# A change to a kernel

A Trainium2 kernel in raw Bass. Each change is traced through the code before it is run; then its result is given, and at the end why.

## The inputs

From the reference program:

~~~python
D_MODEL = 1024
BATCH = 1
SEQ = 256
DEPTH = 2
N_EVEN = (DEPTH + 1) // 2
N_ODD = DEPTH // 2
EPS = 1e-6
GM_GROUPS = 4
GM_CH = D_MODEL // 8
GM_WIDTH = GM_GROUPS * GM_CH
GM_CHUNK = 128
POOL_WINDOWS = (2, 4, 8, 16)
POOL_GROUPS = len(POOL_WINDOWS)
POOL_CH = D_MODEL // 8
POOL_WIDTH = POOL_GROUPS * POOL_CH
POOL_MAXW = max(POOL_WINDOWS)
EVEN_IN = 2 * GM_WIDTH + POOL_WIDTH
EVEN_MIX = GM_WIDTH + POOL_WIDTH
DA_HEADS = D_MODEL // 128
DA_QK_DIM = 64
DA_V_DIM = 2 * DA_QK_DIM
DA_Q_WIDTH = DA_HEADS * 2 * DA_QK_DIM
DA_V_WIDTH = DA_HEADS * DA_V_DIM
ODD_IN = 2 * DA_Q_WIDTH + DA_V_WIDTH
Q_BLOCK = 128
ROPE_THETA = 10000.0
PEER_HEADS = 8
PEER_NKEYS = 128
PEER_EXPERTS = PEER_NKEYS * PEER_NKEYS
PEER_QDIM = 256
PEER_HALF = PEER_QDIM // 2
PEER_TOPK = 16
PEER_TOKEN_BLOCK = 128
DEPTH_2 = 1
N_MEM = 256
D_MIX = D_MODEL
HEAD_DIM = 64
RET_WIDTH = D_MIX // 2
RWKV_WIDTH = D_MIX - RET_WIDTH
RET_HEADS = RET_WIDTH // HEAD_DIM
RWKV_HEADS = RWKV_WIDTH // HEAD_DIM
def setup_inputs(seed=0):
    out = dict(first_inputs(seed))
    for name, value in second_inputs(seed + 1).items():
        if name != "x":
            out[name + "_2"] = value
    return out
def setup_inputs(seed=0):
    import zlib
    import numpy as np
    out = dict(_drawn_inputs(seed))
    spreads = {}
    factors = {'norm_mix': 3.981,
     'norm_ffn': 3.41,
     'ev_g_v': 8.0,
     'ev_b_s': 7.454,
     'ev_pool_scale': 6.049,
     'od_lam_q1': 8.0,
     'od_g_sub': 7.06,
     'ret_gn_w_2': 2.876,
     'ret_gn_b_2': 7.042,
     'rwkv_w_up_2': 8.0,
     'rwkv_a0_2': 3.865,
     'rwkv_a_up_2': 3.745,
     'rwkv_k_k_2': 3.352,
     'rwkv_k_a_2': 2.755,
     'rwkv_gn_w_2': 3.26,
     'rwkv_gn_b_2': 7.379,
     'norm_xattn_2': 8.0,
     'norm_mem_2': 7.089,
     'norm_mlp_2': 5.928}
    for name, (base, spread) in spreads.items():
        noise = np.random.default_rng([zlib.crc32(name.encode()), seed]).standard_normal(out[name].shape)
        drawn = base * np.exp(spread * noise) if base else spread * noise
        out[name] = __import__('jax').numpy.asarray(drawn.astype(out[name].dtype))
    for name, factor in factors.items():
        out[name] = (out[name] * factor).astype(out[name].dtype)
    return out
~~~

## The kernel

This version passes the check below. Parts that the changes do not touch are left out, as marked.

~~~python
import math
import numpy as np
import concourse.bass as bass
from concourse import mybir
F32 = mybir.dt.float32
F32R = mybir.dt.float32r
I32 = mybir.dt.int32
U32 = mybir.dt.uint32
ALU = mybir.AluOpType
ACT = mybir.ActivationFunctionType
AX_X = mybir.AxisListType.X
P = 128
D = 1024
KB = D // P
T = 256
TT = T // P
BANK = 512
RING = 4
HEADS, TOPK, KEYS = 8, 16, 128
# ... lines 20 to 22 left out
LAM_INIT = 0.8 - 0.6 * math.exp(-0.3)
# ... lines 24 to 33 left out
    rot = np.zeros((P, P), np.float32)
# ... lines 35 to 50 left out
    at = 0
# ... lines 52 to 75 left out
    before, upto = row < column, row <= column
# ... lines 77 to 86 left out
        self.sem = nc.alloc_semaphore(name)
        self.base = 0
    def at(self, n):
        return n + self.base
    def close(self, raised):
        self.base += raised
class Chain:
    def __init__(self, signal, engine):
        self.steps, self.engine, self.n = signal, engine, 0
# ... lines 96 to 107 left out
        self.at = sb("pick_at", [P, TT, 2, TOPK], U32)
        self.at_f = sb("pick_at_f", [P, TT, 2, TOPK])
        self.sums = sums
# ... lines 111 to 137 left out
        self.scratch = over("scratch", [P, 2 * KB * T], F32, h_at)
# ... lines 139 to 151 left out
        self.squares = sb("squares", [P, 2, T])
        self.kept = sb("kept", [P, 16 * T])
# ... lines 154 to 158 left out
        self.zeros = self.kept[:, 3 * D:4 * D]
# ... lines 160 to 163 left out
        self.gain = sb("gain", [P, 4, KB])
        self.trig = sb("trig", [P, 4, T])
        self.pick = Picks(sb, self.kept[:, 3 * D + RING * P:4 * D].rearrange("p (t a b) -> p t a b", t=TT, a=TOPK))
        self.banks = nc.alloc_psum_tensor("bank", [P, 8 * BANK], F32)
        self.bank = [self.banks[:, i * BANK:(i + 1) * BANK] for i in range(8)]
# ... lines 169 to 171 left out
    def sig(self, name):
        if name not in self.flags:
            self.flags[name] = Signal(self.nc, name)
        return self.flags[name]
    def c(self, name):
        a, b = CONST[name]
        return self.const[:, a:b]
    def col(self, name, n=None):
        a, b = COLS[name]
        return self.cols[:, a:b] if n is None else self.cols[:, a + n:a + n + 1]
    def keep_warm(self, count, bank=7):
        for _ in range(count):
            self.nc.tensor.matmul(self.bank[bank][:], self.c("zeros"), self.const[:, 0:BANK], start=True, stop=True)
# ... lines 185 to 237 left out
    def square(self, act, src, n, ready=None):
        squared, added = self.sig("squared"), self.sig("squares_added")
# ... lines 240 to 245 left out
        squared, added = self.sig("squared"), self.sig("squares_added")
# ... lines 247 to 252 left out
    def sum_squares(self, pe):
        squared, added, summed = self.sig("squared"), self.sig("squares_added"), self.sig("square_sums")
        sums = self.bank[4][:, 0:T]
        pe.wait_ge(added.sem, added.at(KB - 2))
        self.nc.tensor.matmul(sums, self.c("ones"), self.work[:, T:2 * T], start=True, stop=False)
        pe.wait_ge(squared.sem, squared.at(KB))
        self.nc.tensor.matmul(sums, self.c("ones"), self.squares[:, 1, :], start=False, stop=True).then_inc(summed.sem, 1)
    def prepare_root(self):
        self.nc.scalar.preload_act_table_set(ROOT_TABLE)
    def take_root(self, act, root):
        summed, logged = self.sig("square_sums"), self.sig("root_logged")
        act.wait_ge(summed.sem, summed.at(1))
        self.nc.scalar.activation(root, self.bank[4][:, 0:T], ACT.Ln, bias=self.c("eps"), scale=1.0 / D).then_inc(logged.sem, 1)
        act.wait_ge(logged.sem, logged.at(1))
        return self.nc.scalar.activation(root, root, ACT.Exp, scale=-0.5)
# ... lines 268 to 270 left out
    def square_apart(self, act, parts, src, n, ready=None):
        squared = self.sig("squared")
# ... lines 273 to 276 left out
        squared, summed = self.sig("squared"), self.sig("square_sums")
        for n in range(KB):
            pe.wait_ge(squared.sem, squared.at(n + 1))
            mm = self.nc.tensor.matmul(self.bank[4][:, 0:T], self.c("ones"), parts[:, n, :], start=(n == 0), stop=(n == KB - 1))
# ... lines 281 to 291 left out
    def linear(self, engine, take, groups=1, rhs=None, loads=(), aside=None, per_tile=1, norm=None, squares=None, root=None, aside_act=None, issue=None, halves=None, first=None):
        nc, sig = self.nc, self.sig
# ... lines 294 to 303 left out
            def _(sp):
                for dst, name in loads:
                    sp.dma_start(dst, self.dram[name]).then_inc(loaded.sem, 16)
                self.stream(sp, seg, k)
                if loads:
                    sp.wait_ge(loaded.sem, loaded.at(16 * len(loads)))
# ... lines 310 to 472 left out
    def copy_to(self, dst, func=ACT.Identity, offset=0):
# ... lines 474 to 483 left out
        for dst, name in pairs:
# ... lines 485 to 507 left out
    nc, sig = core.nc, core.sig
    step, weighed = sig("mod_step"), sig("mod_weighed")
# ... lines 510 to 512 left out
        part = mod[:, first:last]
        link(nc.vector.tensor_tensor(part, part, core.col("ada_b")[:, first:last], ALU.add))
    def gain(layer, which, name):
        scale = core.mod[:, layer, (3 * which + 1) * KB:(3 * which + 2) * KB]
# ... lines 517 to 525 left out
        block = modulation_block(core, n)
# ... lines 527 to 558 left out
CLEARINGS = 4
def clear_table(core, eng, layer):
    cleared, zeros = core.sig("table_cleared"), core.zeros.unsqueeze(1).to_broadcast([P, P * P // D // CLEARINGS, D])
    table = core.table[layer].rearrange("(p c n w) o -> c p n (w o)", p=P, c=CLEARINGS, w=D)
    eng.wait_ge(core.sig("zeros_made").sem, layer + 1)
    for c in range(CLEARINGS):
        eng.dma_start(table[c], zeros).then_inc(cleared.sem, 16)
class MemoryProjection:
    def __init__(self, core):
        self.core = core
        self.seg, k = core.take_segment()
        self.following = core.segments[k + 1]
        self.used, self.kept = core.sig("tiles_used"), core.sig("memory_kept")
# ... lines 572 to 590 left out
        core = self.core
# ... lines 592 to 601 left out
        core = self.core
# ... lines 603 to 606 left out
    nc, sig = core.nc, core.sig
# ... lines 608 to 639 left out
        def _(pool):
            nc.gpsimd.memset(core.zeros, 0.0).then_inc(sig("zeros_made").sem, 1)
        @block.tensor
        def _(pe):
            pe.wait_ge(tables.sem, 16)
            core.sum_parts(pe, view(core.scratch, 0, KB, T))
            core.keep_warm(12)
        @block.vector
        def _(dve):
            nc.vector.memset(core.scratch[:, 9 * T:9 * T + 1], 0.0).then_inc(sig("bank_free").sem, RING)
            nc.vector.memset(core.scratch[:, 10 * T:10 * T + 1], 0.0).then_inc(sig("tiles_used").sem, RING)
            dve.wait_ge(silu_kept.sem, 1)
            dve.wait_ge(cols_loaded.sem, 16)
            for n, _ in enumerate(modulations(core, dve, range(0, FIRST_MODS))):
                if n == 12:
                    core.first_parts(dve, "lows")
    core.close_parts_root()
    sig("bank_free").close(RING)
def angle_parts(core):
    A = core.arena
    return (A[:, 8192:8192 + 2 * T].bitcast(I32), view(A, 8704, 2, T), A[:, 9216:9216 + T], view(A, 9472, 4, T))
def angles(core, dve, loads):
    nc, loaded, step = core.nc, core.sig("small_loaded"), core.sig("mod_step")
# ... lines 663 to 690 left out
def transposes(core, pe, src, dst_banks, raised):
    for n, block in enumerate(src):
        mm = core.nc.tensor.transpose(dst_banks[n // 4][:, (n % 4) * P:(n % 4 + 1) * P], block, core.c("ident"))
        if n % 4 == 3 or n == len(src) - 1:
            mm.then_inc(raised.sem, 1)
def token_major(core, jobs, aside=None):
    nc, sig = core.nc, core.sig
    turned, kept = sig("turned"), sig("turned_kept")
    groups = []
    for src, dst in jobs:
# ... lines 701 to 706 left out
        def _(pe):
            for n, (src, dst, t, b) in enumerate(groups):
                if n >= 4:
                    pe.wait_ge(kept.sem, kept.at(n - 3))
                transposes(core, pe, [src[:, b + i, t * P:(t + 1) * P] for i in range(4)], [core.bank[n % 4]], turned)
        @block.scalar
        def _(act):
            for n, (src, dst, t, b) in enumerate(groups):
                act.wait_ge(turned.sem, turned.at(n + 1))
                nc.scalar.activation(dst[:, t, b * P:(b + 4) * P], core.bank[n % 4][:], ACT.Identity).then_inc(kept.sem, 1)
        if aside is not None:
            @block.vector
            def _(dve):
                for _ in aside(dve):
                    pass
# ... lines 722 to 724 left out
    nc, sig, A = core.nc, core.sig, core.arena
    proj = view(A, 2048, 12, T)
# ... lines 727 to 729 left out
    centred, squares, tokens = view(A, 5120, 4, T), view(A, 6144, 4, T), view(A, 7168, 2, 4 * P)
    spatial, bias = view(A, 8192, 4, P), view(A, 8704, 4, P)
# ... lines 732 to 734 left out
    step, loaded = sig("dve_step"), sig("small_loaded")
# ... lines 736 to 739 left out
    root = core.work[:, 0:T]
    with nc.Block() as block:
        @block.sync
        def _(sp):
            n[0] = core.load(sp, [(spatial, "ev_w_s"), (bias, "ev_b_s"), (inv_count, "inv_count"),
                                    (w_pool, "ev_w_pool"), (mask, "even_mask")])
            for q in range(4, 6):
                load_modulations(core, sp, q)
# ... lines 748 to 751 left out
                mm = nc.tensor.matmul(mean, core.c("ones"), v[:, g, :], start=(g == 0), stop=(g == 3))
# ... lines 753 to 756 left out
                mm = nc.tensor.matmul(var, core.c("ones"), squares[:, g, :], start=(g == 0), stop=(g == 3))
# ... lines 758 to 760 left out
        def _(act):
            nc.scalar.activation(v, v, ACT.Gelu).then_inc(gelus.sem, 1)
            nc.scalar.activation(u, u, ACT.Gelu)
            clear_table(core, act, 0)
            act.wait_ge(vars_.sem, vars_.at(1))
            nc.scalar.activation(root, var, ACT.Sqrt, bias=core.c("eps"), scale=1.0 / 512).then_inc(rooted.sem, 1)
# ... lines 767 to 796 left out
    token_major(core, [(centred, tokens)], aside=lambda dve: modulations(core, dve, range(30, 34)))
    mixed, pools = sig("spatial_mixed"), sig("pool_mixed")
# ... lines 799 to 821 left out
        def _(act):
            for g in range(4):
                act.wait_ge(pools.sem, pools.at(g + 1))
                nc.scalar.activation(cat[:, 4 + g, :], core.bank[4 + g][:, 0:T], ACT.Identity, scale=core.col("ev_pool_scale", g))
# ... lines 826 to 837 left out
    nc, sig, A = core.nc, core.sig, core.arena
# ... lines 839 to 846 left out
    scored, kept = sig("keys_scored"), sig("key_scores_kept")
# ... lines 848 to 860 left out
        def _(act):
            for g in range(TT * 4):
                act.wait_ge(scored.sem, scored.at(g + 1))
                nc.scalar.activation(core.arena[:, SCORES_AT + g * BANK:SCORES_AT + (g + 1) * BANK], core.bank[g % 4][:], ACT.Identity) \
                    .then_inc(kept.sem, 1)
            core.first_parts(act, "high")
            if turning:
                nc.scalar.activation(core.trig[:], angle_parts(core)[3], ACT.Sin)
        @block.vector
        def _(dve):
            core.first_parts(dve, "lows")
# ... lines 872 to 881 left out
    sums = lambda n: b.sums[:, n].rearrange("p a b -> p (a b)")
# ... lines 883 to 957 left out
def load_gates(core, sp, layer, n):
    slot = n % RING
    if n >= RING:
        weighed = core.sig("acts_weighed")
# ... lines 962 to 969 left out
def peer_scores(core, layer):
    nc, sig = core.nc, core.sig
    used, free, step, picked = sig("tiles_used"), sig("bank_free"), sig("dve_step"), sig("experts_picked")
    exped, gated, turned, cleared = sig("gates_exped"), sig("gates_ready"), sig("turned"), sig("table_cleared")
# ... lines 974 to 983 left out
        def _(sp):
            if layer == 0:
                for n in range(EARLY_MODS, EARLY_MODS + 2):
                    load_later_modulation(core, sp, n)
            core.stream(sp, seg, k)
# ... lines 989 to 1018 left out
        def _(pool):
            pool.wait_ge(cleared.sem, 16 * CLEARINGS * (layer + 1))
            scatter_gates(core, pool, layer, range(SCATTERED_EARLY))
# ... lines 1022 to 1056 left out
def peer_weigh(core, layer):
    nc, sig, b = core.nc, core.sig, core.pick
    seconds, firsts, spread, taken = (sig(n) for n in ("seconds_ready", "firsts_ready", "gates_spread", "gates_taken"))
# ... lines 1060 to 1069 left out
    with nc.Block() as block:
        @block.gpsimd
        def _(pool):
            scatter_gates(core, pool, layer, range(SCATTERED_EARLY, HEADS))
        @block.sync
        def _(sp):
            sp.wait_ge(scattered.sem, scattered.at(16 * TOPK * HEADS))
            for n in range(RING):
                load_gates(core, sp, layer, n)
# ... lines 1079 to 1105 left out
        def _(act):
# ... lines 1107 to 1116 left out
            for g in range(groups):
                act.wait_ge(distant.sem, distant.at(g + 1))
                nc.scalar.activation(group(hot_first, g), group(hot_first, g), ACT.Relu, bias=core.c("ones")[:, 0:1],
                                     scale=-1.0).then_inc(firsts.sem, 1)
# ... lines 1121 to 1123 left out
        def _(dve):
# ... lines 1125 to 1132 left out
            def multiply(g):
                dve.wait_ge(spread.sem, spread.at(g + 2))
                part = acts[:, :, P + 4 * g:P + 4 * g + 8]
# ... lines 1136 to 1151 left out
def peer_output(core, layer):
    nc, sig = core.nc, core.sig
    used, summed, rounded, split = sig("tiles_used"), sig("experts_summed"), sig("act_rounded"), sig("act_split")
    early, late, turned = sig("early_tokens_kept"), sig("late_tokens_kept"), sig("turned")
    kept = sig("x_kept")
# ... lines 1157 to 1160 left out
    tokens = view(core.arena, 0, TT, D)
    out = [core.bank[4 + n] for n in range(2 * TT)]
    halves = [slice(h * BANK, (h + 1) * BANK) for h in range(2)]
    squares = view(core.arena, 4096, KB, T)
    weighed = sig("acts_weighed")
    mem_loaded, mem_squared, mem_added, mem_summed, mem_logged = (
        sig(n) for n in ("mem_loaded", "mem_squared", "mem_added", "mem_summed", "mem_logged"))
    mem_total = core.work[:, T:2 * T]
    with nc.Block() as block:
# ... lines 1170 to 1203 left out
                nc.tensor.matmul(core.bank[0][:, 0:T], core.c("ones"), mem_total, start=True, stop=True).then_inc(mem_summed.sem, 1)
# ... lines 1205 to 1235 left out
                nc.scalar.activation(mem_total, core.bank[0][:, 0:T], ACT.Ln, bias=core.c("eps"), scale=1.0 / D).then_inc(mem_logged.sem, 1)
# ... lines 1237 to 1248 left out
        def _(dve):
# ... lines 1250 to 1270 left out
            for h in range(2):
                if h == 0:
                    dve.wait_ge(summed.sem, summed.at(3))
                else:
                    dve.wait_ge(used.sem, seg.first + RING + P)
                nc.vector.tensor_copy(tokens[:, 1, halves[h]], out[2 + h][:]).then_inc(late.sem, 1)
            for d in range(KB):
                if d % 2 == 0:
                    dve.wait_ge(turned.sem, turned.at(d // 2 + 1))
                core.add_to_x(lambda n: core.mod[:, layer, 5 * KB + n:5 * KB + n + 1])(
                    d, core.bank[d // 2][:, (d % 2) * T:(d % 2 + 1) * T]).then_inc(kept.sem, 1)
# ... lines 1282 to 1298 left out
def rope(core, src, dst, pairs, cos, sin, clearing=False, memory=None):
    nc, sig = core.nc, core.sig
    swapped, taken, straight = sig("halves_swapped"), sig("halves_taken"), sig("straight_ready")
    step = sig("dve_step")
    two = [P, 2, T]
    cosb, sinb = (a.unsqueeze(1).to_broadcast(two) for a in (cos, sin))
    side = core.scratch[:, 0:4 * BANK].rearrange("p (b n t) -> p b n t", b=4, n=2)
    with nc.Block() as block:
        @block.tensor
        def _(pe):
            for n in range(pairs):
                if n >= 4:
                    pe.wait_ge(taken.sem, taken.at(n - 3))
                nc.tensor.matmul(core.bank[n % 4][:], core.c("rot"), src[:, 2 * n:2 * n + 2, :], start=True, stop=True) \
                    .then_inc(swapped.sem, 1)
# ... lines 1314 to 1319 left out
            def _(sp):
                memory.load(sp, 0)
            @block.scalar
            def _(act):
                memory.high(act, 3)
                memory.keep(act, 0)
        if clearing:
            @block.scalar
            def _(act):
                clear_table(core, act, 1)
        @block.gpsimd
        def _(pool):
            if clearing:
                nc.gpsimd.memset(core.zeros, 0.0).then_inc(sig("zeros_made").sem, 1)
            for n in range(pairs):
                nc.gpsimd.tensor_tensor(dst[:, 2 * n:2 * n + 2, :], src[:, 2 * n:2 * n + 2, :], cosb, ALU.mult) \
                    .then_inc(straight.sem, 1)
        @block.vector
        def _(dve):
            link = Chain(step, dve)
            for n in range(pairs):
                dve.wait_ge(swapped.sem, swapped.at(n + 1))
                i = nc.vector.tensor_tensor(side[:, n % 4], core.bank[n % 4][:].rearrange("p (n t) -> p n t", n=2), sinb, ALU.mult)
                i.then_inc(taken.sem, 1)
                dve.wait_ge(taken.sem, taken.at(n + 1))
                dve.wait_ge(straight.sem, straight.at(n + 1))
                part = dst[:, 2 * n:2 * n + 2, :]
# ... lines 1347 to 1351 left out
def block_rms(core, src, blocks, ones, count, eps, squares, root, centre=None, memory=None, tiles=(), highs=(), lows=()):
    nc, sig = core.nc, core.sig
    step, meaned, squared, summed, logged = (sig(n) for n in ("dve_step", "mean_ready", "squared", "square_sums", "logged"))
# ... lines 1355 to 1357 left out
    with nc.Block() as block:
        @block.tensor
        def _(pe):
            if centre is not None:
                for n in range(banks):
                    nc.tensor.matmul(core.bank[n][:], core.c(ones), src_f[:, n * BANK:(n + 1) * BANK], start=True, stop=True) \
                        .then_inc(meaned.sem, 1)
            for n in range(banks):
                pe.wait_ge(squared.sem, squared.at(n + 1))
                nc.tensor.matmul(core.bank[4 + n][:], core.c(ones), squares_f[:, n * BANK:(n + 1) * BANK], start=True, stop=True) \
                    .then_inc(summed.sem, 1)
            if memory is None:
                core.keep_warm(banks + 1, bank=3)
# ... lines 1371 to 1374 left out
            def _(sp):
                memory.load(sp, *tiles)
        @block.scalar
        def _(act):
            core.prepare_root()
            if memory is not None:
                memory.high(act, *highs)
            for n in range(banks):
                act.wait_ge(summed.sem, summed.at(n + 1))
                nc.scalar.activation(root_f[:, n * BANK:(n + 1) * BANK], core.bank[4 + n][:], ACT.Ln, bias=eps,
                                     scale=1.0 / count).then_inc(logged.sem, 1)
            act.wait_ge(logged.sem, logged.at(banks))
            nc.scalar.activation(root_f, root_f, ACT.Exp, scale=-0.5)
# ... lines 1388 to 1390 left out
        def _(dve):
            link = Chain(step, dve)
            for n in range(banks):
                part = slice(n * BANK, (n + 1) * BANK)
                if centre is not None:
                    dve.wait_ge(meaned.sem, meaned.at(n + 1))
                    link(nc.vector.scalar_tensor_tensor(out=flat(centre)[:, part], in0=core.bank[n][:], scalar=-1.0 / count,
                                                        in1=src_f[:, part], op0=ALU.mult, op1=ALU.add))
                    nc.vector.tensor_tensor(squares_f[:, part], flat(centre)[:, part], flat(centre)[:, part], ALU.mult) \
                        .then_inc(squared.sem, 1)
                else:
                    nc.vector.tensor_tensor(squares_f[:, part], src_f[:, part], src_f[:, part], ALU.mult).then_inc(squared.sem, 1)
# ... lines 1403 to 1407 left out
    for s in (squared, summed, logged):
        s.close(banks)
def odd_mixer(core):
    nc, sig, A = core.nc, core.sig, core.arena
    proj, turned, tokens, o = view(A, 0, 24, T), view(A, 6144, 16, T), view(A, 10240, 2, 8 * P), view(A, 12288, 8, T)
    squares, root = view(A, 14336, 8, T), view(A, 16384, 8, T)
    mask = A[:, 18432:18432 + 384]
    probs = A[:, 18816:18816 + 2 * 768].rearrange("p (b m k) -> p b m k", b=2, m=2)
    combined, combined_T = view(A, 20352, 2, 384), view(A, 21120, 2, 384)
    lam = A[:, 21888:21888 + 256].rearrange("p (n d) -> p n d", n=4)
    peak, total, minus_lam = A[:, 22144:22152], A[:, 22152:22160], A[:, 22160:22164]
    product, gain = A[:, 22164:22164 + 64], A[:, 22228:22229]
    def every_second(dve, blocks):
        for _ in modulations(core, dve, blocks):
            yield
            yield
    def loads(act, blocks):
        for n in blocks:
            yield
            load_later_modulation(core, act, n)
            yield
# ... lines 1429 to 1462 stand in the diff
    span = (slice(0, P), slice(P, 3 * P))
    with nc.Block() as block:
        @block.tensor
        def _(pe):
            def scores(h):
                if h >= 2:
                    pe.wait_ge(scored_taken.sem, scored_taken.at(h - 1))
                for m in range(2):
                    half = slice(64 * m, 64 * m + 64)
                    for i in range(2):
# ... lines 1473 to 1478 stand in the diff
                if h + 2 < HEADS:
                    scores(h + 2)
# ... lines 1481 to 1486 stand in the diff
                    mm = nc.tensor.transpose(flips[:, at * P:(at + 1) * P], w[:, c * P:(c + 1) * P], core.c("ident"))
                mm.then_inc(flipped.sem, 1)
                pe.wait_ge(kept.sem, kept.at(h + 1))
                if h >= 2:
                    pe.wait_ge(mixed_taken.sem, mixed_taken.at(h - 1))
                out = core.bank[6 + h % 2]
                v = tokens[:, :, h * P:(h + 1) * P]
# ... lines 1494 to 1499 stand in the diff
            def peaks(h):
                dve.wait_ge(scored.sem, scored.at(h + 1))
                if h >= 2:
                    dve.wait_ge(weighed.sem, weighed.at(h - 1))
                s = probs[:, h % 2]
                for m in range(2):
                    i = nc.vector.scalar_tensor_tensor(out=s[:, m], in0=core.bank[2 * (h % 2) + m][:, 0:384], scalar=0.125,
                                                       in1=mask, op0=ALU.mult, op1=ALU.add)
                i.then_inc(scored_taken.sem, 1)
                dve.wait_ge(scored_taken.sem, scored_taken.at(h + 1))
                mine = peak[:, 4 * (h % 2):4 * (h % 2) + 4]
                nc.vector.tensor_reduce(mine[:, 0:2], s[:, :, 0:P], AX_X, ALU.max)
# ... lines 1512 to 1520 stand in the diff
                link(nc.vector.reciprocal(mine, mine))
                for i in range(2):
                    j = nc.vector.tensor_tensor(sums(h, 1, i), sums(h, 1, i), minus_lam[:, 3:4], ALU.mult)
                link(j)
                for i in range(2):
                    j = nc.vector.tensor_scalar(s[:, 1, span[i]], s[:, 1, span[i]], sums(h, 1, i), None, ALU.mult)
                link(j)
                if h >= 2:
                    dve.wait_ge(flipped.sem, flipped.at(h - 1))
                for i in range(2):
# ... lines 1531 to 1559 stand in the diff
    core.linear("vector", halves=o, first=scaled, take=core.add_to_x(lambda n: core.mod[:, 1, n + 2 * KB:n + 2 * KB + 1]), squares=core.x, root=core.work[:, 0:T],
                aside=lambda dve: every_second(dve, range(ODD_BY, 2 * MODS)),
                issue=lambda act: loads(act, range(ODD_BY + 2, 2 * MODS)))
def norm_in_place(core, gain):
    nc, kept = core.nc, core.sig("x_kept")
    root, squares = core.work[:, 0:T], view(core.arena, 4096, KB, T)
    with nc.Block() as block:
        @block.vector
        def _(dve):
            for k in range(KB):
                nc.vector.scalar_tensor_tensor(out=core.x[:, k, :], in0=core.x[:, k, :], scalar=core.col(gain, k), in1=root,
                                               op0=ALU.mult, op1=ALU.mult).then_inc(kept.sem, 1)
        @block.scalar
        def _(act):
            core.prepare_root()
            for k in range(KB):
                core.square_apart(act, squares, core.x, k, kept)
            core.take_root(act, root)
        @block.tensor
        def _(pe):
            core.keep_warm(1)
            core.sum_parts(pe, squares)
            core.keep_warm(ROOT_IDLE)
    kept.close(KB)
    core.close_parts_root()
def second_projection(core):
    nc, sig = core.nc, core.sig
    multiplied, rounded = sig("mem_scaled"), sig("mem_rounded")
    scaled, gain, root = view(core.arena, 14592, KB, T), core.col("norm_mem_2"), core.work[:, T:2 * T]
    def on_vector(dve):
        for c in range(KB):
            nc.vector.scalar_tensor_tensor(out=scaled[:, c, :], in0=core.mem[:, c, :], scalar=gain[:, c:c + 1], in1=root,
# ... lines 1592 to 1597 left out
    def on_scalar(act):
        for c in range(KB):
            yield
            act.wait_ge(multiplied.sem, multiplied.at(c + 1))
            nc.scalar.activation(core.mem_high[:, c, :], scaled[:, c, :], ACT.Identity).then_inc(rounded.sem, 1)
# ... lines 1603 to 1608 left out
def scaled_and_shifted(core, dst, src, gain, bias):
    for b in range(4):
        i = core.nc.vector.tensor_scalar(dst[:, b, :], src[:, b, :], core.col(gain, b), core.col(bias, b), ALU.mult, ALU.add)
    return i
def retention(core, memory):
    nc, sig, A = core.nc, core.sig, core.arena
    proj, turned, tokens = view(A, 0, 31, T), view(A, 10496, 8, T), view(A, 12544, 2, 4 * P)
    decay, scores = view(A, 13568, 8, 3 * P), view(A, 16640, 8, 3 * P)
    y, cat = view(A, 19712, 4, T), view(A, 20736, 8, T)
    rope(core, proj[:, 0:8], turned, 4, core.trig[:, 3, :], core.trig[:, 2, :], memory=memory)
    token_major(core, [(proj[:, 8:12], tokens)])
    scored, decayed, mixed, loaded = sig("heads_scored"), sig("heads_weighed"), sig("heads_mixed"), sig("small_loaded")
    differ, scaled, shift = sig("shift_differences"), sig("shifts_scaled"), view(A, 22784, 15, T)
    on_pool = range(8, 15)
    mu = lambda b: core.col("rwkv_mu_2", b) if b < 14 else core.col("rwkv_mu_tail")[0:32]
    rows = lambda x, b: x[0:P if b < 14 else 32, b, :]
    p = proj[:, 16:31]
# ... lines 1626 to 1628 left out
    with nc.Block() as block:
        @block.sync
        def _(sp):
            n[0] = core.load(sp, [(A[:, 13568:13568 + 8 * 384], "decay")] + later)
            memory.load(sp, 1, 2)
        @block.gpsimd
        def _(pool):
            pool.wait_ge(differ.sem, differ.at(4))
            for b in on_pool:
                i = nc.gpsimd.tensor_scalar(rows(shift, b), rows(shift, b), mu(b), None, ALU.mult)
            i.then_inc(scaled.sem, 1)
            pool.wait_ge(scaled.sem, scaled.at(1))
            for b in on_pool:
                nc.gpsimd.tensor_tensor(rows(p, b), rows(p, b), rows(shift, b), ALU.add)
        @block.tensor
        def _(pe):
            for h in range(8):
# ... lines 1646 to 1652 left out
                nc.tensor.matmul(core.bank[h % 4][:, T:3 * P], k[:, P:T], q[:, P:T], start=True, stop=True).then_inc(scored.sem, 1)
            for h in range(8):
# ... lines 1655 to 1661 left out
                nc.tensor.matmul(out[:, P:T], tokens[:, 1, h * 64:(h + 1) * 64], scores[:, h, T:3 * P], start=False, stop=True,
                                 skip_group_check=True).then_inc(mixed.sem, 1)
        @block.vector
        def _(dve):
# ... lines 1666 to 1671 left out
            for h in range(8):
                nc.vector.scalar_tensor_tensor(out=rows(p, h), in0=rows(shift, h), scalar=mu(h), in1=rows(p, h),
                                               op0=ALU.mult, op1=ALU.add)
                dve.wait_ge(scored.sem, scored.at(h + 1))
# ... lines 1676 to 1679 left out
        def _(act):
            memory.high(act, 4)
            memory.keep(act, 1, 2)
            memory.high(act, 5)
            for b in range(4):
                act.wait_ge(mixed.sem, mixed.at(2 * b + 2))
                nc.scalar.activation(y[:, b, :], core.bank[4 + b][:, 0:T], ACT.Identity)
# ... lines 1687 to 1691 left out
    centred, squares, root = view(A, 13568, 4, T), view(A, 14592, 4, T), view(A, 15616, 4, T)
    block_rms(core, y, 4, "half_ones", 64, core.c("eps_ret"), squares, root, centre=centred, memory=memory, tiles=(3,),
              highs=(6,), lows=(5, 6))
    gated, step = sig("gate_activated"), sig("dve_step")
    with nc.Block() as block:
        @block.sync
        def _(sp):
            memory.load(sp, 4)
        @block.tensor
        def _(pe):
            memory.multiply(pe, 4)
        @block.scalar
        def _(act):
            nc.scalar.activation(squares, proj[:, 12:16], ACT.Silu).then_inc(gated.sem, 1)
            memory.keep(act, 4)
            memory.high(act, 7)
        @block.vector
        def _(dve):
            link = Chain(step, dve)
            link(nc.vector.tensor_tensor(centred, centred, root, ALU.mult))
            link(scaled_and_shifted(core, centred, centred, "ret_gn_w_2", "ret_gn_b_2"))
            dve.wait_ge(gated.sem, gated.at(1))
            nc.vector.tensor_tensor(cat[:, 0:4], centred, squares, ALU.mult)
            step.used = link.n
    step.close(step.used)
    gated.close(1)
def rwkv(core, memory):
    nc, sig, A = core.nc, core.sig, core.arena
    proj, cat = view(A, 0, 31, T), view(A, 20736, 8, T)
    step = sig("dve_step")
# ... lines 1722 to 1727 left out
    sig_w, a, gate, kk, squares, norm = area(0), area(2), area(3), area(4), area(5), area(6)
    hidden, sums = sig("hidden_ready"), sig("low_rank_ready")
# ... lines 1730 to 1744 left out
        def _(sp):
            memory.load(sp, 5)
# ... lines 1747 to 1760 left out
        def _(dve):
            for b in range(4):
                nc.vector.tensor_scalar(kk[:, b, :], k[:, b, :], core.col("rwkv_k_k_2", b), None, ALU.mult)
            memory.low(dve, 7, 8)
    hidden.close(1)
    sums.close(4)
    squared, summed, bounded, logged, rooted = (sig(x) for x in (
# ... lines 1768 to 1772 left out
    with nc.Block() as block:
        @block.sync
        def _(sp):
            cols[0] = core.load(sp, [(reset, "reset")])
            memory.load(sp, 6, 7, 8)
# ... lines 1778 to 1798 left out
        def _(pe):
            pe.wait_ge(squared.sem, squared.at(1))
            for i in range(2):
                mm = nc.tensor.matmul(core.bank[i][:], core.c("half_ones"), flat(squares)[:, i * BANK:(i + 1) * BANK], start=True, stop=True)
            mm.then_inc(summed.sem, 1)
            memory.multiply(pe, 6, 7, 8)
        @block.scalar
        def _(act):
            core.prepare_root()
            memory.high(act, 9)
            for i in range(2):
                part = flat(norm)[:, i * BANK:(i + 1) * BANK]
# ... lines 1811 to 1827 left out
    exped = sig("decays_exped")
    with nc.Block() as block:
        @block.sync
        def _(sp):
            memory.load(sp, 9, 10, 11)
        @block.tensor
        def _(pe):
            memory.multiply(pe, 9, 10, 11)
# ... lines 1836 to 1856 left out
        def _(act):
            act.wait_ge(exped.sem, exped.at(1))
            for dst, src, scale in ((upto, decay_sum, 1.0), (before, before, 1.0), (inverse, decay_sum, -1.0), (rest, rest, 1.0)):
                nc.scalar.activation(dst, src, ACT.Exp, scale=scale).then_inc(exped.sem, 1)
            memory.high(act, 12)
            for n in (9, 10, 11):
                memory.keep(act, n)
                memory.high(act, n + 4)
# ... lines 1865 to 1881 left out
    def tile(t):
# ... lines 1883 to 1901 left out
            def _(dve):
                for n, (_, _, dst, which) in enumerate(kinds):
                    for g in range(2):
                        dve.wait_ge(full.sem, full.at(2 * n + g + 1))
                        nc.vector.tensor_tensor(dst[:, g:8:2, :], half4(2 * n + g), mask(which), ALU.mult)
            @block.gpsimd
            def _(pool):
                for g in range(8):
                    nc.gpsimd.tensor_copy(inv[:, g, :], eye2)
                    nc.gpsimd.tensor_copy(inv_T[:, g, :], eye2)
# ... lines 1912 to 1945 left out
        with nc.Block() as block:
# ... lines 1947 to 1992 left out
            def _(dve):
# ... lines 1994 to 2006 left out
                for c in range(2):
                    dve.wait_ge(full.sem, full.at(6 + c))
                    sums = core.bank[5 + c][:].rearrange("p (o n k) -> p o n k", o=2, n=4)
# ... lines 2010 to 2017 left out
    part = lambda h: slice(64 * (h % 2), 64 * (h % 2) + 64)
# ... lines 2019 to 2053 left out
        def _(pe):
            for i in range(2):
                mm = nc.tensor.matmul(core.bank[i][:], core.c("half_ones"), flat(bonus_terms)[:, i * BANK:(i + 1) * BANK],
                                      start=True, stop=True)
            mm.then_inc(full.sem, 1)
            memory.multiply(pe, 14, 15)
        @block.sync
        def _(sp):
            memory.load(sp, 14, 15)
        @block.scalar
        def _(act):
            memory.keep(act, 14, 15)
# ... lines 2066 to 2279 left out
        def _(dve):
            for k in range(KB):
                nc.vector.scalar_tensor_tensor(out=core.x[:, k, :], in0=core.x[:, k, :], scalar=gain[:, k:k + 1], in1=root,
                                               op0=ALU.mult, op1=ALU.mult).then_inc(scaled.sem, 1)
        @block.sync
        def _(sp):
            for k in range(0, KB, 2):
                sp.wait_ge(scaled.sem, scaled.at(k + 2))
                sp.dma_start(out[:, k:k + 2, :], core.x[:, k:k + 2, :]).then_inc(stored.sem, 16)
            sp.wait_ge(stored.sem, 16 * (KB // 2))
# ... lines 2290 to 2313 left out
~~~

## The check

Each version is built for the chip and then run in the instruction-level simulator with its race detector on. The run must end, and the outputs must be finite and agree with the reference within bounds. A version can fail by a data race, a semaphore race, a deadlock, NaN or inf, wrong values, a read of memory that it has not written, or a refusal by the build. The simulator fills memory that was never written with NaN and refuses most reads of bytes that still belong to an earlier tile.

## Change 1, to the kernel above

~~~diff
--- before.py
+++ after.py
@@ -1429,34 +1429,70 @@
     core.linear("scalar", core.copy_to(proj), loads=[(mask, "attn_mask"), (lam, "od_lam")], norm=mixer_norm(core, 1),
                 aside=lambda dve: every_second(dve, range(MIXED_BY, ODD_BY)),
                 issue=lambda act: loads(act, range(MIXED_BY + 2, ODD_BY + 2)))
-    rope(core, proj[:, 0:16], turned, 8, core.trig[:, 1, :], core.trig[:, 0, :], clearing=True)
-    token_major(core, [(proj[:, 16:24], tokens)])
-    step, act_step = sig("dve_step"), sig("lam_exped")
+    step, exped_lam, lam_summed = sig("dve_step"), sig("lam_exped"), sig("lam_summed")
+    swapped, taken, straight = sig("halves_swapped"), sig("halves_taken"), sig("straight_ready")
+    flipped, kept = sig("turned"), sig("turned_kept")
+    cosb, sinb = (core.trig[:, i, :].unsqueeze(1).to_broadcast([P, 2, T]) for i in (1, 0))
+    side = core.scratch[:, 0:4 * BANK].rearrange("p (b n t) -> p b n t", b=4, n=2)
+    quarters = [(t, b) for t in range(TT) for b in (0, 4)]
     with nc.Block() as block:
         @block.tensor
         def _(pe):
-            core.keep_warm(3)
+            def swap(n):
+                if n >= 4:
+                    pe.wait_ge(taken.sem, taken.at(n - 3))
+                nc.tensor.matmul(core.bank[n % 4][:], core.c("rot"), proj[:, 2 * n:2 * n + 2, :], start=True, stop=True) \
+                    .then_inc(swapped.sem, 1)
+            for n in range(4):
+                swap(n)
+            for n, (t, b) in enumerate(quarters):
+                transposes(core, pe, [proj[:, 16 + b + i, t * P:(t + 1) * P] for i in range(4)], [core.bank[4 + n]], flipped)
+                swap(4 + n)
+        @block.gpsimd
+        def _(pool):
+            nc.gpsimd.memset(core.zeros, 0.0).then_inc(sig("zeros_made").sem, 1)
+            for n in range(8):
+                nc.gpsimd.tensor_tensor(turned[:, 2 * n:2 * n + 2, :], proj[:, 2 * n:2 * n + 2, :], cosb, ALU.mult) \
+                    .then_inc(straight.sem, 1)
+        @block.scalar
+        def _(act):
+            clear_table(core, act, 1)
+            core.prepare_root()
+            act.wait_ge(lam_summed.sem, lam_summed.at(1))
+            nc.scalar.activation(minus_lam[:, 0:2], minus_lam[:, 0:2], ACT.Exp).then_inc(exped_lam.sem, 1)
+            for n, (t, b) in enumerate(quarters):
+                act.wait_ge(flipped.sem, flipped.at(n + 1))
+                nc.scalar.activation(tokens[:, t, b * P:(b + 4) * P], core.bank[4 + n][:], ACT.Identity).then_inc(kept.sem, 1)
         @block.vector
         def _(dve):
             link = Chain(step, dve)
             for i in range(2):
                 link(nc.vector.tensor_tensor(product, lam[:, 2 * i], lam[:, 2 * i + 1], ALU.mult))
                 link(nc.vector.tensor_reduce(minus_lam[:, i:i + 1], product, AX_X, ALU.add))
-            nc.vector.tensor_scalar(gain, core.col("od_g_sub"), 1.0 - LAM_INIT, None, ALU.mult).then_inc(sig("lam_summed").sem, 1)
-            dve.wait_ge(act_step.sem, act_step.at(1))
+            nc.vector.tensor_scalar(gain, core.col("od_g_sub"), 1.0 - LAM_INIT, None, ALU.mult).then_inc(lam_summed.sem, 1)
+            for n in range(8):
+                dve.wait_ge(swapped.sem, swapped.at(n + 1))
+                nc.vector.tensor_tensor(side[:, n % 4], core.bank[n % 4][:].rearrange("p (n t) -> p n t", n=2), sinb, ALU.mult) \
+                    .then_inc(taken.sem, 1)
+                dve.wait_ge(taken.sem, taken.at(n + 1))
+                dve.wait_ge(straight.sem, straight.at(n + 1))
+                part = turned[:, 2 * n:2 * n + 2, :]
+                nc.vector.tensor_tensor(part, part, side[:, n % 4], ALU.add)
+            dve.wait_ge(exped_lam.sem, exped_lam.at(1))
             link(nc.vector.tensor_tensor(minus_lam[:, 3:4], minus_lam[:, 1:2], minus_lam[:, 0:1], ALU.subtract))
             link(nc.vector.tensor_scalar(minus_lam[:, 3:4], minus_lam[:, 3:4], LAM_INIT, None, ALU.subtract))
             step.used = link.n
-        @block.scalar
-        def _(act):
-            act.wait_ge(sig("lam_summed").sem, sig("lam_summed").at(1))
-            nc.scalar.activation(minus_lam[:, 0:2], minus_lam[:, 0:2], ACT.Exp).then_inc(act_step.sem, 1)
     step.close(step.used)
-    act_step.close(1)
-    sig("lam_summed").close(1)
+    exped_lam.close(1)
+    lam_summed.close(1)
+    for s in (swapped, taken, straight):
+        s.close(8)
+    flipped.close(4)
+    kept.close(4)
     scored, peaked, exped, weighed, flipped, kept, mixed = (sig(x) for x in (
         "heads_scored", "heads_peaked", "heads_exped", "heads_weighed", "heads_flipped", "flips_kept", "heads_mixed"))
     scored_taken, mixed_taken = sig("scores_taken"), sig("mixed_taken")
+    squared, summed, logged = sig("squared"), sig("square_sums"), sig("logged")
     of = lambda a, h, m, i: a[:, 4 * (h % 2) + 2 * i + m:4 * (h % 2) + 2 * i + m + 1]
     sums = lambda h, m, i: of(total, h, m, i)
     minus_peak = lambda h, m, i: of(peak, h, m, i)
@@ -1473,6 +1509,12 @@
                         mm = nc.tensor.matmul(core.bank[2 * (h % 2) + m][:, span[i]], turned[half, h, i * P:(i + 1) * P],
                                               turned[half, 8 + h, 0:(i + 1) * P], start=True, stop=True)
                 mm.then_inc(scored.sem, 1)
+            def sum_squares(h):
+                pe.wait_ge(squared.sem, squared.at(h + 1))
+                if h == HEADS - 1:
+                    pe.wait_ge(logged.sem, logged.at(h - 1))
+                nc.tensor.matmul(core.bank[4 + (h + 1) % 2][:, 0:T], core.c("ones"), squares[:, h, :], start=True, stop=True) \
+                    .then_inc(summed.sem, 1)
             scores(0)
             scores(1)
             for h in range(HEADS):
@@ -1481,6 +1523,8 @@
                 pe.wait_ge(weighed.sem, weighed.at(h + 1))
                 if h >= 2:
                     pe.wait_ge(kept.sem, kept.at(h - 1))
+                if h >= 3:
+                    pe.wait_ge(logged.sem, logged.at(h - 2))
                 w = combined[:, h % 2, :]
                 flips = core.bank[4 + h % 2]
                 for c, at in ((0, 0), (1, 1), (2, 2)):
@@ -1494,6 +1538,14 @@
                 nc.tensor.matmul(out[:, 0:T], v[:, 0, :], combined_T[:, h % 2, 0:T], start=True, stop=False)
                 nc.tensor.matmul(out[:, P:T], v[:, 1, :], combined_T[:, h % 2, T:3 * P], start=False, stop=True) \
                     .then_inc(mixed.sem, 1)
+                if h:
+                    sum_squares(h - 1)
+            sum_squares(HEADS - 1)
+        @block.gpsimd
+        def _(pool):
+            for h in range(HEADS):
+                pool.wait_ge(mixed_taken.sem, mixed_taken.at(h + 1))
+                nc.gpsimd.tensor_tensor(squares[:, h, :], o[:, h, :], o[:, h, :], ALU.mult).then_inc(squared.sem, 1)
         @block.vector
         def _(dve):
             link = Chain(step, dve)
@@ -1512,9 +1564,8 @@
                 link(nc.vector.tensor_reduce(mine[:, 2:4], s[:, :, P:3 * P], AX_X, ALU.max))
                 nc.vector.tensor_scalar(mine, mine, -1.0, None, ALU.mult).then_inc(peaked.sem, 1)
             peaks(0)
+            peaks(1)
             for h in range(HEADS):
-                if h + 1 < HEADS:
-                    peaks(h + 1)
                 dve.wait_ge(exped.sem, exped.at(h + 1))
                 s = probs[:, h % 2]
                 mine = total[:, 4 * (h % 2):4 * (h % 2) + 4]
@@ -1531,29 +1582,44 @@
                     j = nc.vector.scalar_tensor_tensor(out=combined[:, h % 2, span[i]], in0=s[:, 0, span[i]], scalar=sums(h, 0, i),
                                                        in1=s[:, 1, span[i]], op0=ALU.mult, op1=ALU.add)
                 j.then_inc(weighed.sem, 1)
+                if h + 2 < HEADS:
+                    peaks(h + 2)
             step.used = link.n
         @block.scalar
         def _(act):
-            for h in range(HEADS + 1):
-                if h < HEADS:
-                    act.wait_ge(peaked.sem, peaked.at(h + 1))
-                    s = probs[:, h % 2]
-                    for m in range(2):
-                        for i in range(2):
-                            j = nc.scalar.activation(s[:, m, span[i]], s[:, m, span[i]], ACT.Exp, bias=minus_peak(h, m, i),
-                                                     accum_out=sums(h, m, i))
-                    j.then_inc(exped.sem, 1)
+            def exponentials(h):
+                act.wait_ge(peaked.sem, peaked.at(h + 1))
+                part = probs[:, h % 2]
+                for m in range(2):
+                    for i in range(2):
+                        j = nc.scalar.activation(part[:, m, span[i]], part[:, m, span[i]], ACT.Exp, bias=minus_peak(h, m, i),
+                                                 accum_out=sums(h, m, i))
+                j.then_inc(exped.sem, 1)
+            def take_mixed(h):
+                act.wait_ge(mixed.sem, mixed.at(h + 1))
+                nc.scalar.activation(o[:, h, :], core.bank[6 + h % 2][:, 0:T], ACT.Identity).then_inc(mixed_taken.sem, 1)
+            def take_root(h):
+                act.wait_ge(summed.sem, summed.at(h + 1))
+                nc.scalar.activation(root[:, h, :], core.bank[4 + (h + 1) % 2][:, 0:T], ACT.Ln, bias=core.c("eps"), scale=1.0 / P) \
+                    .then_inc(logged.sem, 1)
+                act.wait_ge(logged.sem, logged.at(h + 1))
+                nc.scalar.activation(root[:, h, :], root[:, h, :], ACT.Exp, scale=-0.5)
+            exponentials(0)
+            for h in range(HEADS):
+                if h + 1 < HEADS:
+                    exponentials(h + 1)
+                act.wait_ge(flipped.sem, flipped.at(h + 1))
+                nc.scalar.activation(combined_T[:, h % 2], core.bank[4 + h % 2][:, 0:384], ACT.Identity).then_inc(kept.sem, 1)
                 if h >= 1:
-                    act.wait_ge(mixed.sem, mixed.at(h))
-                    nc.scalar.activation(o[:, h - 1, :], core.bank[6 + (h - 1) % 2][:, 0:T], ACT.Identity).then_inc(mixed_taken.sem, 1)
-                if h < HEADS:
-                    act.wait_ge(flipped.sem, flipped.at(h + 1))
-                    src, dst = core.bank[4 + h % 2], combined_T[:, h % 2]
-                    nc.scalar.activation(dst, src[:, 0:384], ACT.Identity).then_inc(kept.sem, 1)
+                    take_mixed(h - 1)
+                if h >= 2:
+                    take_root(h - 2)
+            take_mixed(HEADS - 1)
+            take_root(HEADS - 2)
+            take_root(HEADS - 1)
     step.close(step.used)
-    for s in (scored, peaked, exped, weighed, flipped, kept, mixed, scored_taken, mixed_taken):
+    for s in (scored, peaked, exped, weighed, flipped, kept, mixed, scored_taken, mixed_taken, squared, summed, logged):
         s.close(HEADS)
-    block_rms(core, o, 8, "ones", P, core.c("eps"), squares, root)
     def scaled(n):
         part = o[:, 2 * n:2 * n + 2, :]
         return nc.vector.scalar_tensor_tensor(out=part, in0=part, scalar=gain, in1=root[:, 2 * n:2 * n + 2, :], op0=ALU.mult, op1=ALU.mult)
~~~

### Trace

1. Hunks in order.
   - Hunk 1 replaces `rope(...)`, `token_major(...)` and the lambda block by one block. It touches swaps in banks 0–3, transposes in banks 4–7, `side` in `core.scratch`, `turned`, `tokens`, `minus_lam`, `zeros`, and semaphores `halves_swapped`/`halves_taken`/`straight_ready` (close 8), `turned`/`turned_kept` (close 4), `lam_exped`, `lam_summed`.
   - Hunk 2 adds `sum_squares(h)` on PE, writing bank `4 + (h + 1) % 2`.
   - Hunk 3 adds a wait on `logged` before the flips.
   - Hunk 4 issues `sum_squares` after the mixing and adds a GpSimd squaring loop into `squares[:, h, :]`.
   - Hunk 5 moves `peaks(h + 1)`: 0 and 1 up front, then `peaks(h + 2)` after `weighed`.
   - Hunk 6 does the same move's tail, reorders ScalarE with `take_root`, closes `squared`, `square_sums`, `logged` by 8, and removes `block_rms`.

2. Block 1, PE against VectorE. `swap(0..3)` fill banks 0–3. Swap 4 follows transposes 0 and waits `taken.at(1)`. Swap 7 waits `taken.at(4)`. VectorE trip 0 waits `swapped.at(1)`, reads bank 0 and raises `taken`, so bank 0 is free before swap 4. Trip 7 needs swap 7, which needs only trip 3. There are eight increments on each of the three semaphores, matching `s.close(8)`.

3. Are transposes into banks 4–7 ordered with their readers? `transposes` with four blocks raises `turned` once, at `n % 4 == 3`. ScalarE waits `flipped.at(n + 1)` and reads bank 4+n. Each bank is written once, so no reuse needs a wait. Quarter 3 is (t=1, b=4), which reads `proj[:, 20..23]` and writes `tokens[:, 1, 512:1024]`. Increments total 4, close 4. The PSUM collision rule in the Trainium skill concerns two engines on one bank and quadrant; VectorE stays on 0–3 and ScalarE on 4–7, each behind its semaphore.

4. Could the add of trip 0 still read `side[:, 0]` when trip 4 overwrites it, as the add carries no increment? Before trip 4's multiply, VectorE has waited `taken.at(4)`, raised by the multiply of trip 3. That multiply stands behind add 0 in the queue, and the Trainium skill's VectorE page gives a strict FIFO with a pipe flush between operations. The stale case it warns about is read after write: here `side` is read after `taken.at(n + 1)` and `turned` after `straight.at(n + 1)`. Closed.

5. Lambda chain. `link` covers product and reduction, then `gain` raises `lam_summed`. ScalarE first runs `clear_table(core, act, 1)`, waiting `zeros_made` ≥ 2. GpSimd's memset precedes its multiplies and waits for nothing, so the count reaches 2. ScalarE then exponentiates `minus_lam[:, 0:2]`. VectorE waits `exped_lam` only after all eight rope trips, none of which depends on ScalarE. PE waits only on VectorE. No cycle. `minus_lam[:, 3:4]` is written and reused through `link`.

6. Do the overlapped buffers collide? `tokens` is arena 10240–12288, `turned` 6144–10240, `proj` 0–6144: disjoint. `side` takes 2048 columns of `scratch`. The line placing `scratch` uses `h_at`, whose value is left out; the old rope already wrote it beside live `proj`, `lam` and `turned`, but not beside live `tokens`. The printed lines show no overlap with the arena.

7. New names. `exped_lam` keeps `lam_exped` apart from the later `exped`. `flipped` and `kept` are rebound after the first block has closed and after `flipped.close(4)`. GpSimd operands `o`, `squares`, `turned`, `zeros` are SBUF, as required of an engine without PSUM access.

8. Attention, banks 4 and 5. At PE trip h the flips write bank 4+h%2, then PE waits `kept.at(h + 1)`, mixes, and runs `sum_squares(h - 1)` into bank 4+h%2. ScalarE has therefore finished copying that flip.
   - Trip 1: sum 0 goes to bank 5.
   - Trip 2: flips in bank 4 (only flip 0 earlier, `kept.at(1)`); sum 1 goes to bank 4.
   - Trip 3: flips in bank 5 need sum 0 read; the wait is `logged.at(1)`, exactly that.
   - Trip 7: flips in bank 5 need sum 4 read; `logged.at(5)`.
   - Tail: sum 7 goes to bank 4, last holding sum 5 from trip 6; the wait is `logged.at(6)`, covering sums 0–5.
   
   `logged` is raised by the Ln, the only reader of the bank; the in-place Exp follows `logged.at(h + 1)`.

9. Does ScalarE reading one of banks 4 and 5 meet PE in it? `take_root(h - 2)` reads bank 4+(h-1)%2 while PE can reach `sum_squares(h - 1)` in bank 4+h%2. The next flips, trip h+1, go to 4+(h+1)%2, the bank being read, and wait `logged.at(h - 1)`, which that Ln raises. Ordered.

10. Deadlock, middle trip h=4.
    - ScalarE: `exponentials(5)`, flip 4 copy, `take_mixed(3)`, `take_root(2)`.
    - PE: scores 6, `weighed.at(5)`, `kept.at(3)`, `logged.at(2)`, flips 4, `kept.at(5)`, `mixed_taken.at(3)`, mix 4, `squared.at(4)`, sum 3.
    - `exponentials(5)` needs `peaks(5)`, done at the end of VectorE trip 3, needing scores 5 from PE trip 3.
    - `logged.at(2)` needs `take_root(1)`, ScalarE trip 3, needing sum 1 from PE trip 2.
    - `squared.at(4)` needs `take_mixed(3)`, ScalarE trip 4, which follows `kept.at(5)` and needs mix 3 from PE trip 3.
    - `take_root(2)` needs sum 2 from PE trip 3.
    
    Every dependency points to an earlier position. The first trip needs `peaks(1)` and scores 1, both issued up front.

11. The tail. ScalarE trip 7 takes `take_mixed(6)` and `take_root(5)`. PE trip 7 gets `squared.at(7)` from the former and emits sum 6. The final `take_mixed(7)` needs mix 7, already issued before sum 6. GpSimd then squares head 7, PE has `logged.at(6)`, and sum 7 follows. `take_root(6)` and `take_root(7)` end it. Every counter closed by `HEADS` reaches 8.

12. VectorE reordering: can `peaks(h + 2)` overwrite live data? It waits `weighed.at(h + 1)`, just raised by the last reader of `probs[:, h % 2]`. The `peak` slots of head h were read as biases before `exped.at(h + 1)`, already waited. `total` of that parity is next rewritten by `exponentials(h + 2)`, after `peaked.at(h + 3)`, issued after trip h's readers. `combined` keeps its `flipped.at(h - 1)` wait.

13. ScalarE reordering: is `combined_T[:, h % 2]` overwritten while mix h-2 reads it? The copy at trip h follows `take_mixed(h - 2)` of trip h-1, which waited `mixed.at(h - 1)`. Closed. `o[:, h, :]` is written before `mixed_taken`, on which GpSimd waits; banks 6 and 7 keep the `mixed_taken.at(h - 1)` wait.

14. Values. `ones` times squares gives the column sum over 128 partitions; `scale=1.0 / P` and `eps` match the removed call, and Exp of -0.5 gives the inverse root. All eight `root` rows are written before `scaled` reads them in the next block. The removed `block_rms` closed its three semaphores itself, so closing by 8 here leaves no imbalance. `squares` 14336–16384 and `root` 16384–18432 stop where `mask` begins.

15. Forecast: no fault is found. The riskiest new access is `sum_squares` sharing banks 4 and 5 with the flips, closed by `pe.wait_ge(logged.sem, logged.at(h - 2))` and, for the tail, `logged.at(h - 1)`. Remaining doubt lies in the left-out `scratch` placement and semaphore bases. The version should pass.

Verdict before the run: it passes the check (chance of passing: 90 in 100).

### Result

The version passed the check. It also gave the right result on a Trainium2 chip.

## Why change 1 passed

A near version failed with a data race:

~~~text
PsumBankConflict: PSUM bank conflict (core 0): PE WRITE(bank) and the earlier Activation READ(bank) both use PSUM bank 6, partitions 0-31, and nothing orders them: the earlier instruction is Activation instruction #869 and engine PE is only synchronized with Activation instructions through #867.
Prior Instruction I-8073 : ACT Activation wait:S[square_sums]>=4 out=[dt.float32@arena_set+16384:[[32768, 128], [1, 256]]] in=[dt.float32@bank_set+3328:[[4096, 128], [1, 256]], dt.float32@const_set+850:[[982, 128], [1, 1]], 0.0078125, 0] func=ActivationFunctionType.Ln  update:S[logged]++1
[cut]
~~~

From that version to this one:

~~~diff
--- before.py
+++ after.py
@@ -1512,7 +1512,7 @@
             def sum_squares(h):
                 pe.wait_ge(squared.sem, squared.at(h + 1))
-                if h >= 2:
+                if h == HEADS - 1:
                     pe.wait_ge(logged.sem, logged.at(h - 1))
-                nc.tensor.matmul(core.bank[6 + h % 2][:, T:2 * T], core.c("ones"), squares[:, h, :], start=True, stop=True) \
+                nc.tensor.matmul(core.bank[4 + (h + 1) % 2][:, 0:T], core.c("ones"), squares[:, h, :], start=True, stop=True) \
                     .then_inc(summed.sem, 1)
             scores(0)
@@ -1524,4 +1524,6 @@
                 if h >= 2:
                     pe.wait_ge(kept.sem, kept.at(h - 1))
+                if h >= 3:
+                    pe.wait_ge(logged.sem, logged.at(h - 2))
                 w = combined[:, h % 2, :]
                 flips = core.bank[4 + h % 2]
@@ -1599,5 +1601,5 @@
             def take_root(h):
                 act.wait_ge(summed.sem, summed.at(h + 1))
-                nc.scalar.activation(root[:, h, :], core.bank[6 + h % 2][:, T:2 * T], ACT.Ln, bias=core.c("eps"), scale=1.0 / P) \
+                nc.scalar.activation(root[:, h, :], core.bank[4 + (h + 1) % 2][:, 0:T], ACT.Ln, bias=core.c("eps"), scale=1.0 / P) \
                     .then_inc(logged.sem, 1)
                 act.wait_ge(logged.sem, logged.at(h + 1))
~~~

The likeliest break was a PSUM bank shared by the new per-head sums and another PE writer. Here `sum_squares(h)` writes `core.bank[4 + (h + 1) % 2][:, 0:T]`, a bank the flips also use. At each trip the sum is issued after `kept.at(h + 1)`, so the flip copy is done. The next flips into that bank wait `logged.at(h - 2)`, raised by the Ln that reads the sum: flips 3 (bank 5) wait for Ln 0. The last sum, with no flips into its bank since sum 5, waits `logged.at(h - 1)`.

In the near version the sums lay in `core.bank[6 + h % 2][:, T:2 * T]`, beside the mixing output. Its message names Ln 0: it writes arena 16384, the start of `root`, and reads bank element 3328, the second half of bank 6. The PE write is not named; it is likely the mix of head 2, which waits `kept.at(3)` and `mixed_taken.at(1)` but no `logged`. ScalarE issues copy 2, `take_mixed(1)`, then Ln 0, which fits PE synchronized through #867 and the Ln at #869. Disjoint columns did not help.

The deciding rule, from the PSUM skill page and matching the message: a bank and quadrant must be ordered between engines, whatever the columns.

The trace in hindsight. Steps 8 and 9 decided it: they tied each reuse of banks 4 and 5 to a `kept` or `logged` wait, and recounting their heads, banks and counts gives the same values. One phrase in step 8 is false: Ln as "the only reader of the bank". The flip copy also reads it, `core.bank[4 + h % 2][:, 0:384]`; that read is closed by `kept.at(h + 1)`, which the step itself cites. Step 4 credits the VectorE page with a strict FIFO and a flush between all operations; the FIFO is stated on the TensorE and PSUM pages, and the VectorE page lets an operation that is not held start earlier. The step's conclusion stands, since the wait on `taken.at(4)` is raised by a multiply queued behind add 0. Step 6 rested on the left-out `h_at`, and step 15 named semaphore bases as a doubt; the simulator pass settles both for this check, and the chip run gave the right result.

To carry over. When a new result is placed in a PSUM bank another matmul or transpose also writes, check that each later PE write to that bank is ordered after the reader, even if the columns differ.
